# A change to a kernel

A Trainium2 kernel in Tile for eight cores. Each change is traced through the code before it is run; then its result is given, and at the end why.

## The inputs

From the reference program:

~~~python
D_MODEL = 1024
BATCH = 1
SEQ = 256
DEPTH = 2
EPS = 1e-6
ROPE_THETA = 10000.0
BLOCK = 128
MLA_HEADS = 4
MLA_Q_RANK = 256
MLA_KV_RANK = 128
MLA_NOPE = 128
MLA_ROPE = 64
MLA_V = 128
MLA_QK = MLA_NOPE + MLA_ROPE
MLA_WIDTH = MLA_HEADS * MLA_V
SWA_HEADS = 8
SWA_KV_HEADS = 2
SWA_HEAD_DIM = 64
WINDOW = 128
SWA_WIDTH = SWA_HEADS * SWA_HEAD_DIM
MIX_WIDTH = MLA_WIDTH + SWA_WIDTH
IN_SPLITS = (MLA_Q_RANK, MLA_KV_RANK, MLA_ROPE,
             SWA_HEADS * SWA_HEAD_DIM, SWA_KV_HEADS * SWA_HEAD_DIM, SWA_KV_HEADS * SWA_HEAD_DIM)
IN_COLS = sum(IN_SPLITS)
D_FF = 2816
kernel_name = "hybrid_mla_swa_sink_macaron"
_drawn_inputs = setup_float32
def setup_float32(seed: int = 0) -> dict:
    key = jax.random.key(0)
    ks = iter(jax.random.split(key, 32))
    def w(shape, fan_in):
        return jax.random.normal(next(ks), shape, jnp.float32) * (fan_in ** -0.5)
    def gain(shape):
        return 1.0 + 0.02 * jax.random.normal(next(ks), shape, jnp.float32)
    L = DEPTH
    return {
        "x": jax.random.normal(next(ks), (BATCH, SEQ, D_MODEL), jnp.float32),
        "ffn1_norm": gain((L, D_MODEL)),
        "ffn1_w_gate": w((L, D_MODEL, D_FF), D_MODEL),
        "ffn1_w_up": w((L, D_MODEL, D_FF), D_MODEL),
        "ffn1_w_down": w((L, D_FF, D_MODEL), D_FF),
        "mix_norm": gain((L, D_MODEL)),
        "w_in": w((L, D_MODEL, IN_COLS), D_MODEL),
        "mla_q_a_norm": gain((L, MLA_Q_RANK)),
        "mla_w_q_b": w((L, MLA_Q_RANK, MLA_HEADS * MLA_QK), MLA_Q_RANK),
        "mla_kv_a_norm": gain((L, MLA_KV_RANK)),
        "mla_w_kv_b": w((L, MLA_KV_RANK, MLA_HEADS * (MLA_NOPE + MLA_V)), MLA_KV_RANK),
        "mla_q_norm": gain((L, MLA_QK)),
        "mla_k_norm": gain((L, MLA_QK)),
        "swa_q_norm": gain((L, SWA_HEAD_DIM)),
        "swa_k_norm": gain((L, SWA_HEAD_DIM)),
        "swa_sinks": 0.5 * jax.random.normal(next(ks), (L, SWA_HEADS), jnp.float32),
        "mla_out_norm": gain((L, MLA_WIDTH)),
        "swa_out_norm": gain((L, SWA_WIDTH)),
        "w_o": w((L, MIX_WIDTH, D_MODEL), MIX_WIDTH),
        "ffn2_norm": gain((L, D_MODEL)),
        "ffn2_w_gate": w((L, D_MODEL, D_FF), D_MODEL),
        "ffn2_w_up": w((L, D_MODEL, D_FF), D_MODEL),
        "ffn2_w_down": w((L, D_FF, D_MODEL), D_FF),
    }
def setup_float32(seed=0):
    import zlib
    import numpy as np
    out = dict(_drawn_inputs(seed))
    spreads = {}
    factors = {'ffn1_norm': 4.358,
     'mla_q_a_norm': 6.119,
     'mla_kv_a_norm': 3.104,
     'mla_q_norm': 6.181,
     'mla_k_norm': 6.209,
     'swa_q_norm': 6.41,
     'swa_k_norm': 6.016,
     'swa_sinks': 30.481,
     'mla_out_norm': 11.49,
     'swa_out_norm': 11.419,
     'ffn2_norm': 7.879}
    for name, (base, spread) in spreads.items():
        noise = np.random.default_rng([zlib.crc32(name.encode()), seed]).standard_normal(out[name].shape)
        drawn = base * np.exp(spread * noise) if base else spread * noise
        out[name] = __import__('jax').numpy.asarray(drawn.astype(out[name].dtype))
    for name, factor in factors.items():
        out[name] = (out[name] * factor).astype(out[name].dtype)
    return out
def setup_inputs():
    return {k: jnp.asarray(v).astype(jnp.bfloat16) for k, v in setup_float32(0).items()}
~~~

## The kernel

This version passes the check below. Lines that stand in the diff are not repeated here, as marked.

~~~python
import numpy as np
import ml_dtypes
from concourse import mybir
import concourse.bass as bass
BF = mybir.dt.bfloat16
F16 = mybir.dt.float16
F32 = mybir.dt.float32
ALU = mybir.AluOpType
ACTF = mybir.ActivationFunctionType
AXX = mybir.AxisListType.X
CORES = ("core_a", "core_b", "hbm")
EPS = 1e-6
FT = (128, 128, 96)
def input_shard_spec():
    return {
        "ffn1_w_gate": (None, None, CORES),
        "ffn1_w_up": (None, None, CORES),
        "ffn1_w_down": (None, CORES, None),
        "ffn2_w_gate": (None, None, CORES),
        "ffn2_w_up": (None, None, CORES),
        "ffn2_w_down": (None, CORES, None),
        "mla_w_q_b": (None, None, ("core_a", "core_b")),
        "mla_w_kv_b": (None, None, ("core_a", "core_b")),
        "swa_sinks": (None, CORES),
    }
def _consts():
    p = np.arange(128)
    ident = np.eye(128, dtype=np.float32)
    neg = np.float32(-1e30)
    prev = np.where(p[None, :] > p[:, None], 0.0, neg)
    diag = np.where(p[None, :] <= p[:, None], 0.0, neg)
    fold = np.zeros((128, 128), np.float32)
    for i in range(64):
        for a in (i, i + 64):
            for b in (i, i + 64):
                fold[a, b] = 1.0
    blk = np.zeros((128, 128), np.float32)
    blk[:64, :64] = 1.0
    blk[64:, 64:] = 1.0
    cb = np.concatenate([ident, prev, diag, fold, blk], 1).astype(ml_dtypes.bfloat16)
    pos = np.arange(256, dtype=np.float32)
    inv = (1.0 / (np.float32(10000.0) ** (np.arange(0, 64, 2, dtype=np.float32) / 64))).astype(np.float32)
    ang = (pos[:, None] * inv[None, :]).astype(np.float32)
    cos, sin = np.cos(ang).T, np.sin(ang).T
    trig = np.concatenate([cos, cos, -sin, sin], 0).astype(np.float32)
    return cb, np.ascontiguousarray(trig)
def kernel(tc, ins, outs):
    nc = tc.nc
    out = outs[0]
    V, S, T, G = nc.vector, nc.scalar, nc.tensor, nc.gpsimd
    cb_np, trig_np = _consts()
    cb_d = nc.inline_tensor(cb_np, name="cst_bf")
    trig_d = nc.inline_tensor(trig_np, name="cst_trig")
    pid = nc.sync.partition_id()
    S.preload_act_table_set("natural_log_exp_and_others")
    with (
        tc.sbuf_pool(name="w", bufs=1) as wp,
        tc.sbuf_pool(name="wk", bufs=2) as wk,
        tc.psum_pool(name="pa", bufs=4) as pa,
# ... lines 60 to 106 stand in the diff
            nc.sync.dma_start(out=t[0:96, 2, :], in_=src[256:352, :])
# ... lines 108 to 124 stand in the diff
            G.tensor_copy(q[:, :, 224:256], q[:, :, 128:160])
            if l == 0:
                q32 = wp.tile([128, 2, 256], F32, name="WQB32")
                G.tensor_copy(q32[:], q[:])
                q = q32
            WQB[l] = q
            kv = wp.tile([128, 192], BF, name=f"WKV{l}")
            nc.sync.dma_start(out=kv[:, 0:128], in_=ins["mla_w_kv_b"][l][:, 0:128])
            nc.sync.dma_start(out=kv[:, 128:192], in_=ins["mla_w_kv_b"][l][:, bass.ds((pid % 2) * 64 + 128, 64)])
            if l == 0:
                kv32 = wp.tile([128, 192], F32, name="WKV32")
# ... lines 136 to 153 stand in the diff
                V.memset(t[:], val)
            else:
                V.tensor_copy(t[:], src)
            return t[:]
        ones = const("ones", BF, 1.0)
        ones16 = const("ones16", F16, 1.0)
        halves16 = const("halves16", F16, 0.5)
        ident16 = const("ident16", F16, src=ident)
        blk16 = const("blk16", F16, src=blkm)
        fold = {0: const("fold32", F32, src=foldm), 1: const("fold16", F16, src=foldm)}
        epst = wp.tile([128, 1], F32, name="epst")
        V.memset(epst[:], EPS)
        def rsq(o, i, scale=1.0, bias=None):
            if bias is None:
                S.activation(o, i, ACTF.Ln, scale=scale)
            else:
                S.activation(o, i, ACTF.Ln, scale=scale, bias=bias)
# ... lines 171 to 190 stand in the diff
            S.activation(sq[:], tp[:], ACTF.Square)
            mp = ps.tile([128, 128], F32, name="mp0", tag="s")
            for dt in range(8):
# ... lines 194 to 231 stand in the diff
        for (l, s) in stages:
            for h in range(2):
                k = (l, s, h)
                RS[k] = wp.tile([128, 8, 16 if s == "mx" else 128], F32 if (l, s) == (0, "f1") else F16, name=f"RS{l}{s}{h}")
                if (l, s) == stages[-1]:
                    AGX[k] = wp.tile([128, 1024], BF, name=f"AGX{l}{s}{h}")
                elif (l, s) == stages[0]:
                    AGX[k] = wp.tile([128, 8, 2, 8, 16], F16, name=f"AGX{l}{s}{h}")
                else:
                    AGX[k] = wp.tile([128, 8, 1, 8, 16], F16, name=f"AGX{l}{s}{h}")
        shared = [t[:] for d in (RS, AGX) for t in d.values()]
        with tc.collective(replica_groups=[list(range(8))], shared_outs=shared, sems=24) as cc:
            sems = iter(cc.sems)
            def a2a(dst, src):
                sem = next(sems)
                cc.remote_dma_broadcast_einops(dst, src, remote_sem=sem, rearrange="R p S f -> S p R f")
                cc.wait_inc(sem, 16, acquire=[dst])
            def ag(dst, src, pat="R p f -> S p R f"):
                sem = next(sems)
                cc.remote_dma_broadcast_einops(dst, src, remote_sem=sem, repeat=pat)
                cc.wait_inc(sem, 16, acquire=[dst])
            def ffn_up(l, w, h, xins, rB):
                g = pa.tile([128, 384], F32, name="g", tag="a")
                u = pa.tile([128, 384], F32, name="u", tag="a")
                for dst, W in ((g, WG[l, w]), (u, WU[l, w])):
                    for t in range(3):
                        for dt in range(8):
                            xs = xins(dt)
                            for j, xx in enumerate(xs):
                                T.matmul(dst[:, 128 * t:128 * t + 128], W[:, dt, 128 * t:128 * t + 128], xx,
                                         start=(dt == 0 and j == 0), stop=(dt == 7 and j == len(xs) - 1))
# ... lines 263 to 289 stand in the diff
                Y = wk.tile([128, 8, 8, 16], F32 if first else F16, name="Y1" if first else "Y", tag="big" if first else "Y", bufs=1 if first else 2)
                for half in range(2):
                    d = pd.tile([128, 4, 128], F32, name="d", tag="d")
                    for j in range(4):
                        dt = 4 * half + j
                        for t in range(3):
                            P = FT[t]
                            for q, a in enumerate(aa):
                                T.matmul(d[:, j, :], WD[l, w][0:P, t, 128 * dt:128 * dt + 128], a[0:P, 128 * t:128 * t + 128],
                                         start=(t == 0 and q == 0), stop=(t == 2 and q == len(aa) - 1))
                    ov = Y[:, :, 4 * half:4 * half + 4, :].rearrange("p s d j -> p d s j")
                    iv = d[:].rearrange("p d (s j) -> p d s j", j=16)
                    if half == 0:
                        S.activation(ov, iv, ACTF.Copy)
                    else:
                        V.tensor_copy(ov, iv)
                a2a(RS[l, f"f{w}", h][:], Y[:].rearrange("p s d j -> p s (d j)"))
            def ffn_sum(l, w, h):
                r = RS[l, f"f{w}", h]
                if (l, w) == (0, 1):
                    p = wk.tile([128, 128], F32, name="psum1", bufs=1)
                    V.tensor_reduce(p[:], r[:].rearrange("p r f -> p f r"), AXX, ALU.add)
                    return p
                p = ps.tile([128, 128], F32, name="sum", tag="s")
                for R in range(8):
                    T.matmul(p[:], ident16, r[:, R, :], start=(R == 0), stop=(R == 7))
                return p
            def resid(k, p, c, gcol):
                l, s, h = k
                pv = p[:].rearrange("p (d j) -> p d j", j=16)
                xn = wk.tile([128, 8, 16], F32, name=f"xn{h}")
                V.scalar_tensor_tensor(xn[:], pv, c, X[h][:], ALU.mult, ALU.add)
                X[h] = xn
                if gcol is None:
                    xs = wk.tile([128, 8, 16], BF, name="xs")
                    V.tensor_copy(xs[:], xn[:])
                    tp = pa.tile([16, 8, 128], BF, name="tpo", tag="a")
                    for dt in range(8):
                        T.transpose(tp[:, dt, :], xs[:, dt, :], ident)
                    ob = wk.tile([16, 8, 128], BF, name="ob", tag="Y")
                    S.activation(ob[:, 0:4, :], tp[:, 0:4, :], ACTF.Copy)
                    V.tensor_copy(ob[:, 4:8, :], tp[:, 4:8, :])
                    ag(AGX[k][:], ob[:].rearrange("p a n -> p (a n)"), "R j f -> S (R j) f")
                    nc.sync.dma_start(out=out[0, 128 * h:128 * h + 128, :], in_=AGX[k][:])
                    return
                sq = wk.tile([128, 8, 16], BF, name="sq")
                S.activation(sq[:], xn[:], ACTF.Square)
                xg = wk.tile([128, 8, 16], F32, name="xg")
                V.tensor_tensor(xg[:], xn[:], bc(gc[:, gcol:gcol + 8], 16), ALU.mult)
                mp = ps.tile([128, 16], F32, name="mp", tag="s")
                for dt in range(8):
                    T.matmul(mp[:], ones, sq[:, dt, :], start=(dt == 0), stop=(dt == 7))
                r = wk.tile([128, 16], F32, name="r")
                rsq(r[:], mp[:], 1.0 / 1024, epst[:])
                rb = r[:].unsqueeze(1).to_broadcast([128, 8, 16])
                if (l, s) == (0, "f1"):
                    V.tensor_tensor(xg[:], xg[:], rb, ALU.mult)
                    hs = wk.tile([128, 2, 8, 16], F16, name="hs2")
                    V.tensor_copy(hs[:, 0], xg[:])
                    V.tensor_tensor(hs[:, 1], xg[:], hs[:, 0], ALU.subtract)
                    ag(AGX[k][:].rearrange("p r q d j -> p r (q d j)"), hs[:].rearrange("p q d j -> p (q d j)"))
                else:
                    hs = wk.tile([128, 8, 16], F16, name="hs")
                    V.tensor_tensor(hs[:], xg[:], rb, ALU.mult)
                    ag(AGX[k][:].rearrange("p r q d j -> p r (q d j)"), hs[:].rearrange("p d j -> p (d j)"))
            KN, KR, KS, VM, VS = {}, {}, {}, {}, {}
            for l in range(2):
                D = F32 if l == 0 else F16
                KN[l] = wp.tile([128, 256], D, name=f"KN{l}")
                KR[l] = wp.tile([128, 256], D, name=f"KR{l}")
                KS[l] = wp.tile([128, 256], D, name=f"KS{l}")
                for h in range(2):
                    VM[l, h] = wp.tile([128, 64], F16, name=f"VM{l}{h}")
                    VS[l, h] = wp.tile([128, 64], F16, name=f"VS{l}{h}")
            def mix_attn(l, h):
                D = F32 if l == 0 else F16
                sx = str(l)
                xg = AGX[l, "f1", h]
                nx = 2 if l == 0 else 1
                W = WIN[l]
                hs = slice(128 * h, 128 * h + 128)
                def proj(dst, o):
                    for dt in range(8):
                        for q in range(nx):
                            T.matmul(dst, W[:, dt, o:o + 128], xg[:, :, q, dt, :], start=(dt == 0 and q == 0), stop=(dt == 7 and q == nx - 1))
                a1 = pa.tile([128, 384], F32, name="a1p", tag="a")
                for i, o in ((0, 448), (1, 576), (2, 704)):
                    proj(a1[:, 128 * i:128 * i + 128], o)
                a0 = pa.tile([128, 512], F32, name="a0", tag="a")
                for i, o in ((2, 256), (0, 0), (1, 128), (3, 384)):
                    proj(a0[:, 128 * i:128 * i + 128], o)
                sqs = wk.tile([128, 384], F16, name="sqs")
                S.activation(sqs[:], a1[:], ACTF.Square, scale=SQ)
                rp = wk.tile([128, 384], D, name="rp" + sx, tag="rp")
                V.tensor_tensor(rp[:], a1[:], TR[l][:, h].rearrange("p a n -> p (a n)"), ALU.mult)
                s1 = ps.tile([128, 256], F32, name="s1", tag="s")
                T.matmul(s1[:], halves16, sqs[:, 0:256], start=True, stop=True)
                rqk = wk.tile([128, 256], F32, name="rqk")
                rsq(rqk[:], s1[:], SS / 64, epst[:])
                sqc = wk.tile([128, 384], F16, name="sqc")
                S.activation(sqc[:], a0[:, 0:384], ACTF.Square, scale=SQ)
                cq = wk.tile([128, 2, 128], D, name="cq" + sx, tag="cq")
                for i in range(2):
                    S.activation(cq[:, i, :], a0[:, 128 * i:128 * i + 128], ACTF.Copy, scale=gc[:, 48 + 2 * l + i:49 + 2 * l + i])
                s2 = ps.tile([128, 256], F32, name="s2", tag="s")
                T.matmul(s2[:, 128:256], ones16, sqc[:, 256:384], start=True, stop=True)
                for i in range(2):
                    T.matmul(s2[:, 0:128], ones16, sqc[:, 128 * i:128 * i + 128], start=(i == 0), stop=(i == 1))
                ru = wk.tile([128, 128], F32, name="ru")
                rsq(ru[:], s2[:, 128:256], SS / 128, epst[:])
                ckv = wk.tile([128, 128], D, name="ckv" + sx, tag="ckv")
                V.scalar_tensor_tensor(ckv[:], a0[:, 256:384], gc[:, 52 + l:53 + l], ru[:], ALU.mult, ALU.mult)
                tq = wk.tile([128, 128], F32, name="tq")
                V.tensor_scalar(tq[:], s2[:, 0:128], EPS / 256, EPS * EPS / SS, ALU.mult, ALU.add)
                vt = wk.tile([64, 128], F16, name="vt")
                V.tensor_copy(vt[:], a0[0:64, 384:512])
                vtp = ps.tile([128, 64], F16, name="vtp", tag="s")
                T.transpose(vtp[:], vt[:], ident16[0:64, 0:64])
# ... lines 408 to 413 stand in the diff
                        T.matmul(b0[:, 128 * i:128 * i + 128], WQB[l][:, k, 128 * i:128 * i + 128], cq[:, k, :], start=(k == 0), stop=(k == 1))
                T.matmul(b0[:, 256:384], WKV[l][:, 0:128], ckv[:], start=True, stop=True)
                T.matmul(b0[:, 384:448], ckv[:], WKV[l][:, 128:192], start=True, stop=True)
                sq2 = wk.tile([128, 384], F16, name="sq2")
                S.activation(sq2[:], b0[:, 0:384], ACTF.Square, scale=SQ)
                S.activation(VM[l, h][:], b0[:, 384:448], ACTF.Copy)
                s3 = ps.tile([128, 256], F32, name="s3", tag="s")
                T.matmul(s3[:, 0:128], ones16, sq2[:, 0:128], start=True, stop=False)
                T.matmul(s3[:, 0:128], halves16, sq2[:, 128:256], start=False, stop=True)
                T.matmul(s3[:, 128:256], ones16, sq2[:, 256:384], start=True, stop=False)
                T.matmul(s3[:, 128:256], halves16, sqs[:, 256:384], start=False, stop=True)
                qsw = wk.tile([128, 128], D, name="qsw" + sx, tag="qsw")
                V.tensor_tensor(qsw[:], rp[:, 0:128], rqk[:, 0:128], ALU.mult)
                V.tensor_tensor(KS[l][:, hs], fo[:, 0:128], rqk[:, 128:256], ALU.mult)
                qt = wk.tile([128, 2, 128], F32, name="qt")
                V.tensor_tensor(qt[:].rearrange("p a n -> p (a n)"), b0[:, 0:256], TQ[l][:, h].rearrange("p a n -> p (a n)"), ALU.mult)
                rq_ = wk.tile([128, 128], F32, name="rq_")
                V.scalar_tensor_tensor(rq_[:], s3[:, 0:128], 1.0 / 192, tq[:], ALU.mult, ALU.add)
                rsq(rq_[:], rq_[:], SS)
                qf = wk.tile([128, 2, 128], D, name="qf" + sx, tag="qf")
                V.tensor_tensor(qf[:], qt[:], rq_[:].unsqueeze(1).to_broadcast([128, 2, 128]), ALU.mult)
                rk = wk.tile([128, 128], F32, name="rk")
# ... lines 436 to 441 stand in the diff
                T.matmul(sc[:, 1, 0:nk], ident, maskp[:, 256 - nk:256], start=False, stop=True)
                T.matmul(sc[:, 0, 0:nk], qf[:, 0, :], KN[l][:, 0:nk], start=True, stop=False)
                T.matmul(sc[:, 0, 0:nk], qf[:, 1, :], KR[l][:, 0:nk], start=False, stop=False)
                T.matmul(sc[:, 0, nk - 128:nk], ident, maskp[:, 128:256], start=False, stop=True)
                nm = wk.tile([128, 2], F32, name="nm")
                V.tensor_reduce(nm[:], sc[:, :, 0:nk], AXX, ALU.max, negate=True)
                V.tensor_tensor(nm[:, 1:2], nm[:, 1:2], nsink[:, l:l + 1], ALU.min)
                p = wk.tile([128, 2, 256], F16, name="p")
                sm = wk.tile([128, 3], F32, name="sm")
                S.activation(p[:, 0, 0:nk], sc[:, 0, 0:nk], ACTF.Exp, bias=nm[:, 0:1], accum_out=sm[:, 0:1])
                S.activation(p[:, 1, 0:nk], sc[:, 1, 0:nk], ACTF.Exp, bias=nm[:, 1:2], accum_out=sm[:, 1:2])
                S.activation(sm[:, 2:3], sink[:, l:l + 1], ACTF.Exp, bias=nm[:, 1:2])
                V.tensor_tensor(sm[:, 1:2], sm[:, 1:2], sm[:, 2:3], ALU.add)
                rs = wk.tile([128, 2], F32, name="rs")
# ... lines 456 to 461 stand in the diff
                        T.transpose(pt[:, i, kb, :], p[:, i, 128 * kb:128 * kb + 128], ident16)
                pT = wk.tile([128, 2, 2, 128], F16, name="pT")
                S.activation(pT[:, 0, 0:h + 1], pt[:, 0, 0:h + 1], ACTF.Copy)
                V.tensor_copy(pT[:, 1, 0:h + 1], pt[:, 1, 0:h + 1])
                av = ps.tile([128, 128], F32, name="av", tag="s")
                for i, VV in ((0, VM), (1, VS)):
                    for kb in range(h + 1):
                        T.matmul(av[64 * i:64 * i + 64, :], VV[l, kb][:], pT[:, i, kb, :], start=(kb == 0), stop=(kb == h))
# ... lines 470 to 475 stand in the diff
                S.activation(sq[:], r[:], ACTF.Square, scale=SQ)
                og = wk.tile([128, 8, 16], F32, name="og", tag="xg")
                V.tensor_tensor(og[:], r[:], bc(gout[:, 8 * l:8 * l + 8], 16), ALU.mult)
                so = ps.tile([128, 16], F32, name="so", tag="s")
                for R in range(8):
                    T.matmul(so[:], blk16, sq[:, R, :], start=(R == 0), stop=(R == 7))
                ro = wk.tile([128, 16], F32, name="ro")
                rsq(ro[:], so[:], SS / 512, epst[:])
                mixed = wk.tile([128, 8, 16], F16, name="mixed")
                V.tensor_tensor(mixed[:], og[:], ro[:].unsqueeze(1).to_broadcast([128, 8, 16]), ALU.mult)
                po = pd.tile([128, 128], F32, name="po", tag="d")
                for dt in range(8):
                    for R in range(8):
                        T.matmul(po[:, 16 * dt:16 * dt + 16], WO[l][:, R, 128 * dt:128 * dt + 128], mixed[:, R, :], start=(R == 0), stop=(R == 7))
                return po
            def ffn_in(l, w, h):
                if (l, w) == (0, 1):
# ... lines 493 to 516 stand in the diff
~~~

## The check

Each version is built for the chip and then run in the instruction-level simulator with its race detector on. The run must end, and the outputs must be finite and agree with the reference within bounds. A version can fail by a data race, a semaphore race, a deadlock, NaN or inf, wrong values, a read of memory that it has not written, or a refusal by the build. The simulator fills memory that was never written with NaN and refuses most reads of bytes that still belong to an earlier tile. Tile gives a tile its slot at its first write; tiles of one tag take their slots in the order in which the code first writes them, while other ready work may be reordered; a deadlock over slots is found when the kernel is built. The race detector takes semaphore waits and drains, with what follows from them, as order. Queue order serves between TensorE's matmuls and transposes, except in the row-tile case below; on another engine it does not order a compute instruction's write after an earlier compute instruction's read, whatever the distance. It also counts as data races, when nothing orders them, two engines on one PSUM bank and 32-partition quadrant, reads included; two matmuls from different row tiles of one tiling mode into one bank and quadrant; and two Pool instructions in which different Q7 cores both read or both write the same 16 partitions, the cores being counted from each operand's start partition. A wait on an engine's compute instruction covers its earlier compute instructions. Most reads of SBUF or PSUM bytes last written under another tensor's name are refused, padding included.

## Change 1, to the kernel above

~~~diff
--- before.py
+++ after.py
@@ -60,47 +60,48 @@
         tc.psum_pool(name="pd", bufs=2) as pd,
         tc.psum_pool(name="ps", bufs=2) as ps,
     ):
-        xt = []
-        for b in range(2):
-            t = wp.tile([128, 1024], BF, name=f"xt{b}")
-            nc.sync.dma_start(out=t[:], in_=ins["x"][0, 128 * b:128 * b + 128, :])
-            xt.append(t)
-        cb = wp.tile([128, 640], BF, name="cb")
-        nc.scalar.dma_start(out=cb[:], in_=cb_d[:, :])
-        ident, maskp, foldm, blkm = cb[:, 0:128], cb[:, 128:384], cb[:, 384:512], cb[:, 512:640]
         NR = 72
         rows = wp.tile([NR, 128], BF, name="rows")
         V.memset(rows[:], 0.0)
-        rq = nc.scalar
-        def ld(r, n, ap, c0=0, c1=128):
-            rq.dma_start(out=rows[r:r + n, c0:c1], in_=ap)
-        ld(0, 16, ins["ffn1_norm"][:, :].rearrange("l (a p) -> (l a) p", p=128))
-        ld(16, 16, ins["mix_norm"][:, :].rearrange("l (a p) -> (l a) p", p=128))
-        ld(32, 16, ins["ffn2_norm"][:, :].rearrange("l (a p) -> (l a) p", p=128))
-        ld(48, 4, ins["mla_q_a_norm"][:, :].rearrange("l (a p) -> (l a) p", p=128))
-        ld(52, 2, ins["mla_kv_a_norm"][:, :])
-        ld(54, 2, ins["mla_q_norm"][:, 0:128])
-        ld(56, 2, ins["mla_k_norm"][:, 0:128])
-        for r0, nm, o in ((58, "mla_q_norm", 128), (60, "mla_k_norm", 128), (62, "swa_q_norm", 0), (64, "swa_k_norm", 0)):
-            ld(r0, 2, ins[nm][:, o:o + 64], 0, 64)
-            ld(r0, 2, ins[nm][:, o + 32:o + 64], 64, 96)
-            ld(r0, 2, ins[nm][:, o:o + 32], 96, 128)
+        xt = [wp.tile([128, 1024], BF, name=f"xt{b}") for b in range(2)]
+        cb = wp.tile([128, 640], BF, name="cb")
+        nc.sync.dma_start(out=xt[0][:], in_=ins["x"][0, 0:128, :])
+        nc.scalar.dma_start(out=cb[:], in_=cb_d[:, :])
+        rows0 = wp.tile([8, 128], BF, name="rows0")
+        nc.scalar.dma_start(out=rows0[:], in_=ins["ffn1_norm"][0].rearrange("(a p) -> a p", p=128))
+        ident, maskp, foldm, blkm = cb[:, 0:128], cb[:, 128:384], cb[:, 384:512], cb[:, 512:640]
         rows2 = wp.tile([16, 128], BF, name="rows2")
-        rq.dma_start(out=rows2[:, 0:64], in_=ins["mla_out_norm"][:, :].rearrange("l (a p) -> (l a) p", p=64))
-        rq.dma_start(out=rows2[:, 64:128], in_=ins["swa_out_norm"][:, :].rearrange("l (a p) -> (l a) p", p=64))
         sk = wp.tile([1, 2], BF, name="sk")
-        rq.dma_start(out=sk[:], in_=ins["swa_sinks"][:, :].rearrange("l o -> o l"))
         trig = wp.tile([128, 256], F32, name="trig")
-        rq.dma_start(out=trig[:], in_=trig_d[:, :])
+        def load_rows():
+            def ld(r, n, ap, c0=0, c1=128):
+                nc.sync.dma_start(out=rows[r:r + n, c0:c1], in_=ap)
+            ld(0, 16, ins["ffn1_norm"][:, :].rearrange("l (a p) -> (l a) p", p=128))
+            ld(16, 16, ins["mix_norm"][:, :].rearrange("l (a p) -> (l a) p", p=128))
+            ld(32, 16, ins["ffn2_norm"][:, :].rearrange("l (a p) -> (l a) p", p=128))
+            ld(48, 4, ins["mla_q_a_norm"][:, :].rearrange("l (a p) -> (l a) p", p=128))
+            ld(52, 2, ins["mla_kv_a_norm"][:, :])
+            ld(54, 2, ins["mla_q_norm"][:, 0:128])
+            ld(56, 2, ins["mla_k_norm"][:, 0:128])
+            for r0, nm, o in ((64, "mla_q_norm", 128), (66, "mla_k_norm", 128), (68, "swa_q_norm", 0), (70, "swa_k_norm", 0)):
+                ld(r0, 2, ins[nm][:, o:o + 64], 0, 64)
+            V.tensor_copy(rows[64:72, 64:96], rows[64:72, 32:64])
+            V.tensor_copy(rows[64:72, 96:128], rows[64:72, 0:32])
+            nc.sync.dma_start(out=trig[:], in_=trig_d[:, :])
+            nc.sync.dma_start(out=rows2[:, 0:64], in_=ins["mla_out_norm"][:, :].rearrange("l (a p) -> (l a) p", p=64))
+            nc.sync.dma_start(out=rows2[:, 64:128], in_=ins["swa_out_norm"][:, :].rearrange("l (a p) -> (l a) p", p=64))
+            nc.sync.dma_start(out=sk[:], in_=ins["swa_sinks"][:, :].rearrange("l o -> o l"))
         xo = wp.tile([32, 1024], BF, name="xo")
         WG, WU, WD = {}, {}, {}
-        def load_ffn(l, w):
+        def load_ffn(l, w, first=False):
             nm = f"ffn{w}"
             for D, k in ((WG, "gate"), (WU, "up")):
                 t = wp.tile([128, 8, 384], BF, name=f"W{k}{l}{w}", tag=f"W{k}", bufs=2)
                 G.memset(t[:, :, 352:384], 0.0)
                 nc.sync.dma_start(out=t[:, :, 0:352], in_=ins[f"{nm}_w_{k}"][l].rearrange("(a p) f -> p a f", p=128))
                 D[l, w] = t
+                if first and k == "gate":
+                    nc.sync.dma_start(out=xt[1][:], in_=ins["x"][0, 128:256, :])
             t = wp.tile([128, 3, 1024], BF, name=f"Wd{l}{w}", tag="Wd", bufs=2)
             src = ins[f"{nm}_w_down"][l]
             nc.sync.dma_start(out=t[:, 0:2, :], in_=src[0:256, :].rearrange("(a p) d -> p a d", p=128))
@@ -108,17 +109,6 @@
             WD[l, w] = t
         WIN, WQB, WKV, WO = {}, {}, {}, {}
         def load_mix(l):
-            w = wp.tile([128, 8, 832], BF, name=f"WIN{l}", tag="WIN")
-            src = ins["w_in"][l].rearrange("(a p) f -> p a f", p=128)
-            nc.sync.dma_start(out=w[:, :, 0:384], in_=src[:, :, 0:384])
-            nc.sync.dma_start(out=w[:, :, 704:768], in_=src[:, :, 384:448])
-            nc.sync.dma_start(out=w[:, :, 448:512], in_=src[:, :, bass.ds(pid * 64 + 448, 64)])
-            nc.sync.dma_start(out=w[:, :, 576:640], in_=src[:, :, bass.ds((pid // 4) * 64 + 960, 64)])
-            nc.sync.dma_start(out=w[:, :, 384:448], in_=src[:, :, bass.ds((pid // 4) * 64 + 1088, 64)])
-            for o in (448, 576, 704):
-                G.tensor_copy(w[:, :, o + 64:o + 96], w[:, :, o + 32:o + 64])
-                G.tensor_copy(w[:, :, o + 96:o + 128], w[:, :, o:o + 32])
-            WIN[l] = w
             q = wp.tile([128, 2, 256], BF, name=f"WQB{l}")
             nc.sync.dma_start(out=q[:, :, 0:192], in_=ins["mla_w_q_b"][l].rearrange("(a p) f -> p a f", p=128))
             G.tensor_copy(q[:, :, 192:224], q[:, :, 160:192])
@@ -136,18 +126,27 @@
                 G.tensor_copy(kv32[:], kv[:])
                 kv = kv32
             WKV[l] = kv
+            w = wp.tile([128, 8, 832], BF, name=f"WIN{l}", tag="WIN")
+            src = ins["w_in"][l].rearrange("(a p) f -> p a f", p=128)
+            nc.sync.dma_start(out=w[:, :, 0:384], in_=src[:, :, 0:384])
+            nc.sync.dma_start(out=w[:, :, 704:768], in_=src[:, :, 384:448])
+            nc.sync.dma_start(out=w[:, :, 448:512], in_=src[:, :, bass.ds(pid * 64 + 448, 64)])
+            nc.sync.dma_start(out=w[:, :, 576:640], in_=src[:, :, bass.ds((pid // 4) * 64 + 960, 64)])
+            nc.sync.dma_start(out=w[:, :, 384:448], in_=src[:, :, bass.ds((pid // 4) * 64 + 1088, 64)])
+            for o in (448, 576, 704):
+                G.tensor_copy(w[:, :, o + 64:o + 96], w[:, :, o + 32:o + 64])
+                G.tensor_copy(w[:, :, o + 96:o + 128], w[:, :, o:o + 32])
+            WIN[l] = w
             o = wp.tile([128, 8, 1024], BF, name=f"WO{l}", tag="WO")
             nc.sync.dma_start(out=o[0:64], in_=ins["w_o"][l][0:512, :].rearrange("(r p) d -> p r d", p=64))
             nc.sync.dma_start(out=o[64:128], in_=ins["w_o"][l][512:1024, :].rearrange("(r p) d -> p r d", p=64))
             WO[l] = o
-        load_ffn(0, 1)
+        load_ffn(0, 1, True)
+        load_rows()
         for h in range(2):
             nc.sync.dma_start(out=xo[16 * h:16 * h + 16, :], in_=ins["x"][0, bass.ds(pid * 16 + 128 * h, 16), :])
         load_mix(0)
         load_ffn(0, 2)
-        load_ffn(1, 1)
-        load_mix(1)
-        load_ffn(1, 2)
         def const(nm, dt, val=None, src=None):
             t = wp.tile([128, 128], dt, name=nm)
             if src is None:
@@ -171,20 +170,20 @@
             S.activation(o, o, ACTF.Exp, scale=-0.5)
         SQ = 1.0 / 16
         SS = 256.0
-        gps = ps.tile([128, NR], BF, name="gps", tag="s")
-        T.transpose(gps[:], rows[:], ident[0:NR, 0:NR])
-        gc = wp.tile([128, NR], F32, name="gc")
-        V.tensor_copy(gc[:], gps[:])
+        g0ps = ps.tile([128, 8], BF, name="g0ps", tag="s")
+        T.transpose(g0ps[:], rows0[:], ident[0:8, 0:8])
+        gc0 = wp.tile([128, 8], F32, name="gc0")
+        V.tensor_copy(gc0[:], g0ps[:])
         def bc(ap, n):
             return ap.unsqueeze(2).to_broadcast([128, ap.shape[1], n])
-        XT, R0 = [], []
-        for b in range(2):
+        XT, R0 = {}, {}
+        def prelude(b):
             tp = pa.tile([128, 8, 128], BF, name="tp", tag="a")
             for dt in range(8):
                 T.transpose(tp[:, dt, :], xt[b][:, 128 * dt:128 * dt + 128], ident)
             X0 = wp.tile([128, 2, 8, 128], BF, name=f"XT{b}")
             xg0 = wk.tile([128, 8, 128], F32, name="xg0", tag="big", bufs=1)
-            V.tensor_tensor(xg0[:], tp[:], bc(gc[:, 0:8], 128), ALU.mult)
+            V.tensor_tensor(xg0[:], tp[:], bc(gc0[:], 128), ALU.mult)
             S.activation(X0[:, 0], xg0[:], ACTF.Copy)
             V.tensor_tensor(X0[:, 1], xg0[:], X0[:, 0], ALU.subtract)
             sq = wk.tile([128, 8, 128], BF, name="sq0", tag="Y")
@@ -194,38 +193,43 @@
                 T.matmul(mp[:], ones, sq[:, dt, :], start=(dt == 0), stop=(dt == 7))
             r0 = wp.tile([128, 128], F32, name=f"r0_{b}")
             rsq(r0[:], mp[:], 1.0 / 1024, epst[:])
-            XT.append(X0)
-            R0.append(r0)
+            XT[b] = X0
+            R0[b] = r0
         X = {}
-        xop = ps.tile([128, 8, 32], BF, name="xop", tag="s")
-        for dt in range(8):
-            T.transpose(xop[:, dt, :], xo[:, 128 * dt:128 * dt + 128], ident[0:32, 0:32])
-        for h in range(2):
-            X[h] = wp.tile([128, 8, 16], F32, name=f"X0_{h}")
-            V.tensor_copy(X[h][:], xop[:, :, 16 * h:16 * h + 16])
-        g2ps = ps.tile([128, 16], BF, name="g2ps", tag="s")
-        T.transpose(g2ps[:], rows2[:], ident[0:16, 0:16])
+        gc = wp.tile([128, NR], F32, name="gc")
         gout = wp.tile([128, 16], F32, name="gout")
-        V.tensor_copy(gout[:], g2ps[:])
-        skp = ps.tile([128, 2], F32, name="skp", tag="s")
-        T.matmul(skp[:], ones[0:1, :], sk[:], start=True, stop=True)
         sink = wp.tile([128, 2], F32, name="sink")
-        V.tensor_copy(sink[:], skp[:])
         nsink = wp.tile([128, 2], F32, name="nsink")
-        V.tensor_scalar(nsink[:], sink[:], -1.0, None, ALU.mult)
         gqk = wp.tile([128, 2], F32, name="gqk")
-        V.scalar_tensor_tensor(gqk[:], gc[:, 54:56], 192.0 ** -0.5, gc[:, 56:58], ALU.mult, ALU.mult)
+        def prelude2():
+            gps = ps.tile([128, NR], BF, name="gps", tag="s")
+            T.transpose(gps[:], rows[:], ident[0:NR, 0:NR])
+            V.tensor_copy(gc[:], gps[:])
+            xop = ps.tile([128, 8, 32], BF, name="xop", tag="s")
+            for dt in range(8):
+                T.transpose(xop[:, dt, :], xo[:, 128 * dt:128 * dt + 128], ident[0:32, 0:32])
+            for h in range(2):
+                X[h] = wp.tile([128, 8, 16], F32, name=f"X0_{h}")
+                V.tensor_copy(X[h][:], xop[:, :, 16 * h:16 * h + 16])
+            g2ps = ps.tile([128, 16], BF, name="g2ps", tag="s")
+            T.transpose(g2ps[:], rows2[:], ident[0:16, 0:16])
+            V.tensor_copy(gout[:], g2ps[:])
+            skp = ps.tile([128, 2], F32, name="skp", tag="s")
+            T.matmul(skp[:], ones[0:1, :], sk[:], start=True, stop=True)
+            V.tensor_copy(sink[:], skp[:])
+            V.tensor_scalar(nsink[:], sink[:], -1.0, None, ALU.mult)
+            V.scalar_tensor_tensor(gqk[:], gc[:, 54:56], 192.0 ** -0.5, gc[:, 56:58], ALU.mult, ALU.mult)
         TR, TQ = {}, {}
         def tables(l):
             tr = wp.tile([128, 2, 3, 128], F32, name=f"TR{l}", tag="TR")
             tq = wp.tile([128, 2, 2, 128], F32, name=f"TQ{l}", tag="TQ")
             for h in range(2):
                 tg = trig[:, 128 * h:128 * h + 128]
-                V.tensor_scalar(tr[:, h, 0, :], tg, gc[:, 62 + l:63 + l], 0.125, ALU.mult, ALU.mult)
-                V.tensor_scalar(tr[:, h, 1, :], tg, gc[:, 64 + l:65 + l], None, ALU.mult)
-                V.tensor_scalar(tr[:, h, 2, :], tg, gc[:, 60 + l:61 + l], None, ALU.mult)
+                V.tensor_scalar(tr[:, h, 0, :], tg, gc[:, 68 + l:69 + l], 0.125, ALU.mult, ALU.mult)
+                V.tensor_scalar(tr[:, h, 1, :], tg, gc[:, 70 + l:71 + l], None, ALU.mult)
+                V.tensor_scalar(tr[:, h, 2, :], tg, gc[:, 66 + l:67 + l], None, ALU.mult)
                 V.tensor_copy(tq[:, h, 0, :], gqk[:, l:l + 1].to_broadcast([128, 128]))
-                V.tensor_scalar(tq[:, h, 1, :], tg, gc[:, 58 + l:59 + l], 192.0 ** -0.5, ALU.mult, ALU.mult)
+                V.tensor_scalar(tq[:, h, 1, :], tg, gc[:, 64 + l:65 + l], 192.0 ** -0.5, ALU.mult, ALU.mult)
             TR[l], TQ[l] = tr, tq
         stages = [(l, s) for l in range(2) for s in ("f1", "mx", "f2")]
         RS, AGX = {}, {}
@@ -263,27 +267,27 @@
                 r3 = None if rB is None else rB.unsqueeze(1).to_broadcast([128, 3, 128])
                 def v3(t):
                     return t[:].rearrange("p (t n) -> p t n", t=3)
+                gs = wk.tile([128, 384], F32, name="gs")
+                th = wk.tile([128, 384], F32, name="th")
                 if rB is not None:
-                    gs = wk.tile([128, 384], F32, name="gs", bufs=1)
                     V.tensor_tensor(v3(gs), v3(g), r3, ALU.mult)
+                    S.activation(th[:], gs[:], ACTF.Exp, scale=-1.0)
                 else:
-                    gs = g
-                th = wk.tile([128, 384], F32, name="th")
-                S.activation(th[:], gs[:], ACTF.Exp, scale=-1.0)
+                    S.activation(th[:], g[:], ACTF.Exp, scale=-1.0)
+                    V.tensor_scalar(gs[:], g[:], 1.0 / 16, None, ALU.mult)
                 V.tensor_scalar(th[:], th[:], 1e18, None, ALU.min)
                 S.activation(th[:], th[:], ACTF.Ln, bias=1.0)
                 S.activation(th[:], th[:], ACTF.Exp, scale=-1.0)
+                V.tensor_tensor(gs[:], gs[:], u[:], ALU.mult)
                 if rB is not None:
+                    V.tensor_tensor(v3(gs), v3(gs), r3, ALU.mult)
                     V.tensor_tensor(gs[:], gs[:], th[:], ALU.mult)
-                    V.tensor_tensor(v3(gs), v3(gs), r3, ALU.mult)
-                    V.tensor_tensor(gs[:], gs[:], u[:], ALU.mult)
-                    a = [wk.tile([128, 384], BF, name=f"ahl{j}", bufs=2) for j in range(2)]
+                    a = [wk.tile([128, 384], BF, name=f"ahl{j}") for j in range(2)]
                     S.activation(a[0][:], gs[:], ACTF.Copy)
                     V.tensor_tensor(a[1][:], gs[:], a[0][:], ALU.subtract)
                     return a
-                V.scalar_tensor_tensor(th[:], gs[:], 1.0 / 16, th[:], ALU.mult, ALU.mult)
                 a = wk.tile([128, 384], F16, name="a")
-                V.tensor_tensor(a[:], th[:], u[:], ALU.mult)
+                V.tensor_tensor(a[:], gs[:], th[:], ALU.mult)
                 return [a]
             def ffn_down(l, w, h, aa):
                 first = (l, w) == (0, 1)
@@ -408,6 +412,7 @@
                 V.tensor_copy(VS[l, h][:], vtp[:])
                 fo = ps.tile([128, 256], F32, name="fo", tag="s")
                 T.matmul(fo[:], fold[l], rp[:, 128:384], start=True, stop=True)
+                yield (3.7 * nx, 2.0)
                 b0 = pa.tile([128, 448], F32, name="b0", tag="a")
                 for i in range(2):
                     for k in range(2):
@@ -436,6 +441,7 @@
                 rsq(rk[:], s3[:, 128:256], SS / 192, epst[:])
                 V.tensor_tensor(KN[l][:, hs], b0[:, 256:384], rk[:], ALU.mult)
                 V.tensor_tensor(KR[l][:, hs], fo[:, 128:256], rk[:], ALU.mult)
+                yield (1.5, 2.8)
                 nk = 128 * (h + 1)
                 sc = pa.tile([128, 2, 256], F32, name="sc", tag="a")
                 T.matmul(sc[:, 1, 0:nk], qsw[:], KS[l][:, 0:nk], start=True, stop=False)
@@ -456,6 +462,7 @@
                 V.reciprocal(rs[:], sm[:, 0:2])
                 for i in range(2):
                     V.tensor_scalar(p[:, i, 0:nk], p[:, i, 0:nk], rs[:, i:i + 1], None, ALU.mult)
+                yield (0.6, 2.8)
                 pt = ps.tile([128, 2, 2, 128], F16, name="pt", tag="s")
                 for i in range(2):
                     for kb in range(h + 1):
@@ -470,6 +477,7 @@
                 o = wk.tile([128, 8, 16], F16, name="o")
                 S.activation(o[:].rearrange("p r j -> p (r j)"), av[:], ACTF.Copy)
                 a2a(RS[l, "mx", h][:], o[:])
+                yield (0.8, 3.2)
             def mix_out(l, h):
                 r = RS[l, "mx", h]
                 sq = wk.tile([128, 8, 16], F16, name="sqo")
@@ -493,24 +501,49 @@
                     return (lambda dt: [XT[h][:, 0, dt, :], XT[h][:, 1, dt, :]]), R0[h][:]
                 t = AGX[(l, "mx", h) if w == 2 else (l - 1, "f2", h)]
                 return (lambda dt: [t[:, :, 0, dt, :]]), None
-            for l in range(2):
-                for h in range(2):
+            def chain(h):
+                prelude(h)
+                yield (1.0, 3.0)
+                for l in range(2):
                     xin, rB = ffn_in(l, 1, h)
                     a = ffn_up(l, 1, h, xin, rB)
+                    if l == 0 and h == 1:
+                        prelude2()
+                    yield (6.4, 3.5) if l == 0 else (3.2, 2.0)
+                    if l == 0 and h == 1:
+                        tables(0)
                     ffn_down(l, 1, h, a)
-                tables(l)
-                for h in range(2):
+                    if (l, h) == (0, 1):
+                        load_ffn(1, 1)
+                    yield (3.2, 4.0) if l == 0 else (1.6, 3.3)
                     p = ffn_sum(l, 1, h)
                     resid((l, "f1", h), p, 0.5 if l == 0 else 8.0, 16 + 8 * l)
-                for h in range(2):
-                    mix_attn(l, h)
-                for h in range(2):
+                    yield (0.2, 6.0) if l == 0 else (0.9, 4.0)
+                    yield from mix_attn(l, h)
                     p = mix_out(l, h)
                     resid((l, "mx", h), p, 1.0, 32 + 8 * l)
-                for h in range(2):
+                    if (l, h) == (0, 1):
+                        load_mix(1)
+                        tables(1)
+                    yield (2.6, 4.5)
                     xin, rB = ffn_in(l, 2, h)
                     a = ffn_up(l, 2, h, xin, rB)
+                    yield (3.2, 2.0)
                     ffn_down(l, 2, h, a)
-                for h in range(2):
+                    if (l, h) == (0, 1):
+                        load_ffn(1, 2)
+                    yield (1.6, 3.3)
                     p = ffn_sum(l, 2, h)
                     resid((l, "f2", h), p, 8.0, 8 if l == 0 else None)
+                    yield (0.9, 4.0)
+            gens, ready, pe = [chain(0), chain(1)], [0.0, 0.5], 0.0
+            live = [True, True]
+            while any(live):
+                h = min((i for i in range(2) if live[i]), key=lambda i: ready[i])
+                try:
+                    c = next(gens[h])
+                except StopIteration:
+                    live[h] = False
+                    continue
+                pe = max(pe, ready[h]) + c[0]
+                ready[h] = pe + c[1]
~~~

### Trace

1. The diff, in order.
 - Loads: `rows0` [8,128] is new. `rows` is filled by `load_rows`, with swa/rope gains at rows 64 to 71 and two Vector copies making columns 64:128. `xt[1]` loads after the gate weights.
 - `load_mix`: WQB and WKV move before WIN. Layer-1 loads leave the front.
 - Prelude: `gc0` comes from `g0ps` (tag "s"). `prelude(b)` and `prelude2()` become functions, and `tables` takes columns 64 to 71.
 - `ffn_up`: `gs` is now always an SBUF tile, and the products are reordered.
 - `mix_attn`: four `yield`s, making it a generator.
 - The main loop becomes two generators `chain(0)` and `chain(1)`, interleaved at build time by a `ready`/`pe` model.

2. Gain rows. The loop writes `rows[64:66]` for mla_q rope, 66 for mla_k, 68 for swa_q and 70 for swa_k, each in columns 0:64. The copies then give 64:96 from 32:64 and 96:128 from 0:32, which matches the removed `ld(r0, 2, ins[nm][:, o + 32:o + 64], 64, 96)` and its partner. The copies start at partition 64, with source and destination in the same quadrant. `tables` reads 68+l (swa_q), 70+l (swa_k), 66+l (mla_k) and 64+l (mla_q), each the right gain. Rows 58 to 63 hold the memset zero, so the transpose of 72 rows reads nothing unwritten.

3. `gc0`. `rows0` is written by one DMA over 8 partitions x 128; its transpose gives [128,8], and `bc(gc0[:], 128)` equals the earlier `gc[:, 0:8]` for layer 0. The values are unchanged.

4. `ffn_up` arithmetic. Without rB, `gs = g/16`, then `*u`, then `*th`; the old form was g/16*th*u. With rB, the factors are g*r, u, r and th, the same set. Each Vector instruction has at most one PSUM input (`g` or `u`), as the Trainium skill's PSUM page requires. ScalarE and VectorE both read `g`'s bank; the Exp and the scaling are two instructions that Tile orders by bank. This closes.

5. Interleaving: are names defined before use? The driver, by hand, with `ready=[0,0.5]`, `pe=0`:
 - h0 prelude: pe 1, ready0 4.
 - h1 prelude: pe 2, ready1 5.
 - h0 at 4, `ffn_up(0,1,0)`: pe 10.4, ready0 13.9.
 - h1 at 5, `ffn_up` and `prelude2`: pe 16.8, ready1 20.3.
 - h0 at 13.9, `ffn_down`: pe 20, ready0 24.
 - h1 at 20.3, `tables(0)`, `ffn_down`, `load_ffn(1, 1)`: pe 23.5, ready1 27.5.
 - h0 at 24, `resid` f1: pe 24.2, ready0 30.2.
 - h1 at 27.5, `resid` f1: pe 27.7, ready1 33.7.
 - h0 at 30.2, attention segment 1, `yield (3.7 * nx, 2.0)` with nx = 2: pe 37.6, ready0 39.6.
 - h1 at 33.7, attention segment 1: pe 45, ready1 47.
 - h0 at 39.6, attention segment 2.
 `X[0]`, `gc` and `TR[0]` exist by the time `resid` and attention for h0 use them. `load_ffn(1, 1)` reuses the gate/up/down slots of (0,1) after both chains' uses were written. No missing name here.

6. Which PSUM tiles cross a yield? The pools are `pa` with 4, `pd` with 2 and `ps` with `bufs=2`; PSUM tiles pad to one bank, so 4+2+2 = 8 banks, the whole of PSUM per the Trainium skill's PSUM page. In segment 1, a1, a0, s1, s2 and vtp are last read before the first yield (`V.tensor_copy(VS[l, h][:], vtp[:])` is the final read of vtp). `fo` is different: `fo = ps.tile([128, 256], F32, name="fo", tag="s")` is written just before `yield (3.7 * nx, 2.0)`, while its readers come after it: `V.tensor_tensor(KS[l][:, hs], fo[:, 0:128], ...)` and `V.tensor_tensor(KR[l][:, hs], fo[:, 128:256], rk[:], ALU.mult)`. So `fo` holds one of the two "s" slots over the yield.

7. Does the other chain write "s" tiles during that gap, and does it leave one slot free? By step 5 the order at layer 0 is h0 segment 1, h1 segment 1, h0 segment 2. Tag "s" first writes are then:
 - h0: s1, s2, vtp, fo(0). fo(0) sits in slot A.
 - h1: s1, s2, vtp in slot B one after another; each is freed by its own readers. s1 is freed by `rsq(rqk...)`, s2 by `ru` and `tq`, vtp by the VS copy.
 - h1: fo(1) takes slot B.
 - h0 segment 2: `s3 = ps.tile([128, 256], F32, name="s3", tag="s")`, the third tile wanted.

8. Can either slot be freed before s3(0) is written? fo(0)'s last reader is the KR product, which needs `rk`; `rsq(rk[:], s3[:, 128:256], SS / 192, epst[:])` makes `rk` from s3(0). So slot A waits for s3(0). fo(1) is freed by h1's KR product, which needs h1's own `rk`, hence s3(1), whose first write in code order is after s3(0). So slot B waits for s3(1), which waits behind s3(0). Could reordering place s3(0) before fo(1)? Tiles of one tag are first written in code order, so no. The cycle is s3(0) → free slot → fo(0) → rk(0) → s3(0), with fo(1) holding the other slot.

9. Was this closed earlier? In the old code `mix_attn(l, 0)` ran to its end before `mix_attn(l, 1)` began, so fo and s3 were the only two live "s" tiles. The yield placed between fo and s3 with both chains in step removes that. The lines left out (436 to 441) lie around `rk` and the first score lines; the printed `rsq(rk[:], s3...)` already carries the dependence.

10. Remaining places. `sqs`, `rqk`, `tq`, `rp`, `cq` and `ckv` cross the yield in `wk` with two buffers, one per chain, so they fit. `KN` and `VM` of h0 would be written in h0's segment 2 before h1's segment 3 in code order. SBUF growth is small: `gs` goes from one to two buffers, 1.5 KiB, plus the small rows0 and gc0, against deferred layer-1 loads that keep the same tags.

11. Forecast. The arithmetic, gain rows and name order hold. The fault is certain on every schedule, because the interleaving is fixed by constants at build time: two `fo` tiles occupy both "s" slots while h0's `s3` needs one, and neither can be released. The build should report a deadlock over slots.

Verdict before the run: it deadlocks (chance of passing: 4 in 100).

### Result

The version deadlocked.

~~~text
concourse.bass_interp.DeadlockException: Deadlock detected!
Tile Wgate12_1590 (needed by I-1591, InstMemset from kernel.py::100) is waiting for a slot of tag 'Wgate' of pool 'w' (bufs=2); all of that tag's slots are held by Wgate02_180, Wgate11_681.
Tile Wup12_1593 (needed by I-1594, InstMemset from kernel.py::100) is waiting for a slot of tag 'Wup' of pool 'w' (bufs=2); all of that tag's slots are held by Wup02_183, Wup11_684.
Tile WO1_1393 (needed by I-1394, InstDMACopy from kernel.py::141) is waiting for a slot of tag 'WO' of pool 'w' (bufs=1); all of that tag's slots are held by WO0_177.
Tile Wd12_1596 (needed by I-1597, InstDMACopy from kernel.py::107) is waiting for a slot of tag 'Wd' of pool 'w' (bufs=2); all of that tag's slots are held by Wd02_186, Wd11_687.
Tile s3_1044 (needed by I-1045, InstMatmult from kernel.py::426) is waiting for a slot of tag 's' of pool 'ps' (bufs=2); all of that tag's slots are held by fo_1032, fo_886.
If the tiles on a line above must be live at the same time, raise bufs= for their tag or give some of them another tag.
Core 0, ins I-1046, InstMatmult from kernel.py::427 deadlocked waiting for instruction I-1045, InstMatmult from kernel.py::426 to start in instruction I-1046
Core 0, ins I-1047, InstMatmult from kernel.py::428 deadlocked waiting for instruction I-1046, InstMatmult from kernel.py::427 to start in instruction I-1047
Core 0, ins I-1048, InstMatmult from kernel.py::429 deadlocked waiting for instruction I-1047, InstMatmult from kernel.py::428 to start in instruction I-1048
Core 0, ins I-1048, InstMatmult from kernel.py::429 deadlocked waiting for instruction I-1046, InstMatmult from kernel.py::427 to start in instruction I-1048
Core 0, ins I-1055, InstTensorScalarPtr from kernel.py::436 deadlocked waiting for instruction I-1048, InstMatmult from kernel.py::429 to complete in instruction I-1055
[cut]
~~~

## Trying a fix

Steps 6 to 8 found this fault. The message's s3_1044, first written at line 426, waits for tag 's' of pool 'ps' (bufs=2), held by fo_1032 and fo_886, the two chains' `fo` tiles. Writing `fo` after the yield keeps any 's' tile from crossing it.

~~~diff
--- before.py
+++ after.py
@@ -411,7 +411,7 @@
                 T.transpose(vtp[:], vt[:], ident16[0:64, 0:64])
                 V.tensor_copy(VS[l, h][:], vtp[:])
+                yield (3.7 * nx, 2.0)
                 fo = ps.tile([128, 256], F32, name="fo", tag="s")
                 T.matmul(fo[:], fold[l], rp[:, 128:384], start=True, stop=True)
-                yield (3.7 * nx, 2.0)
                 b0 = pa.tile([128, 448], F32, name="b0", tag="a")
                 for i in range(2):
~~~

`fo` and `s3` now start and end within one segment, so a chain needs both slots only while the other holds none. `rp` crosses the yield with two buffers, one per chain. The driver still alternates: h0's `mix_out` precedes `load_mix(1)`, and h0's second `ffn_down` precedes `load_ffn(1, 2)`, so the weight slots can free. The remaining risk is a second fault hidden by the deadlock, such as a race or a value error. Chance of passing: 86 in 100.

The patched version passed the check.

The run confirms that the patch cures the fault and that the rest of change 1 passes this check; the patched version was not run on a chip. Both chains and all yields stay. Given up is the fold matmul's place ahead of the switch: it now belongs to the second segment, with the yield costs left as they were. Dropping that yield would also mend the fault, at the price of a switch point.

## Why change 1 failed

The deciding rule is stated under "The check": tiles of one tag are first written in code order, so no reordering can put chain 0's `s3` ahead of chain 1's `fo`. The Wgate, Wup, Wd and `WO1` lines of the message are likely consequences, since their slots await later work.

On a chip. The build stops while the instructions are being ordered, so no program exists and nothing reaches a chip.

The trace in hindsight. The forecast was right, and by the real cause; steps 6 to 8 decided it.

Step 5's `pe` and `ready` values recount correctly, as do the 8 banks of step 6 and the 1.5 KiB of step 10.

The patched version differs from the failing one only in the order of the first yield of `mix_attn` and the two `fo` lines, so its pass settles in the simulator the gain rows, name order and `ffn_up` algebra.

To carry over. When two chains are interleaved by yields, list every tile, in PSUM or SBUF, written before a yield and read after it, count one per chain against the tag's `bufs`, and check whether freeing it needs, directly or through other waits, a later tile of the same tag.
